# A change to a kernel

A Trainium2 kernel in Tile. Each change is traced through the code before it is run; then its result is given, and at the end why.

## The inputs

From the reference program:

~~~python
D_MODEL = 1024
BATCH = 1
SEQ = 2048
DEPTH = 1
N_MEM = 256
GRID_W = 64
HEAD_DIM = 128
D_MIX = 2 * D_MODEL
A_WIDTH = D_MIX // 2
A_HEADS = A_WIDTH // HEAD_DIM
A_KV_HEADS = A_HEADS // 4
A_GROUP = A_HEADS // A_KV_HEADS
A_KV_WIDTH = A_KV_HEADS * HEAD_DIM
Q_BLOCK = 128
ROPE_AXIS_DIM = HEAD_DIM // 2
ROPE_THETA = 10000.0
B_WIDTH = D_MIX // 4
B_HEADS = B_WIDTH // HEAD_DIM
B_QKV_WIDTH = 3 * B_WIDTH
N_DIR = 2
CONV_K = 5
CHUNK = 64
M_WIDTH = D_MIX // 4
M_HEADS = M_WIDTH // HEAD_DIM
IN_WIDTHS = (A_WIDTH, A_KV_WIDTH, A_KV_WIDTH, B_QKV_WIDTH, N_DIR * B_HEADS, N_DIR * B_HEADS, M_WIDTH, D_MIX)
IN_WIDTH = A_WIDTH + 2 * A_KV_WIDTH + B_QKV_WIDTH + 2 * N_DIR * B_HEADS + M_WIDTH + D_MIX
EPS = 1e-6
kernel_name = "hybrid_parallel_axialgqa_gdeltanet_memxattn"
_drawn_inputs = setup_inputs
def setup_inputs(seed: int = 0) -> dict:
    key = jax.random.key(seed)
    ks = jax.random.split(key, 16)
    f32 = jnp.float32
    nrm = lambda k, shp: jax.random.normal(k, shp, f32)
    dt = jnp.exp(jax.random.uniform(ks[8], (DEPTH, N_DIR, B_HEADS), f32, np.log(1e-3), np.log(1e-1)))
    return {
        "x": nrm(ks[0], (BATCH, SEQ, D_MODEL)),
        "mem": nrm(ks[1], (BATCH, N_MEM, D_MODEL)),
        "norm_pre_w": 1.0 + 0.02 * nrm(ks[2], (DEPTH, D_MODEL)),
        "w_in": nrm(ks[3], (DEPTH, D_MODEL, IN_WIDTH)) * D_MODEL ** -0.5,
        "q_norm_w": 1.0 + 0.02 * nrm(ks[4], (DEPTH, HEAD_DIM)),
        "k_norm_w": 1.0 + 0.02 * nrm(ks[5], (DEPTH, HEAD_DIM)),
        "conv_w": nrm(ks[6], (DEPTH, CONV_K, B_QKV_WIDTH)) * CONV_K ** -0.5,
        "a_log": jnp.log(jax.random.uniform(ks[7], (DEPTH, N_DIR, B_HEADS), f32, 1.0, 16.0)),
        "dt_bias": dt + jnp.log(-jnp.expm1(-dt)),
        "delta_norm_w": 1.0 + 0.02 * nrm(ks[9], (DEPTH, HEAD_DIM)),
        "mem_norm_w": 1.0 + 0.02 * nrm(ks[10], (DEPTH, D_MODEL)),
        "w_mem_kv": nrm(ks[11], (DEPTH, D_MODEL, 2 * M_WIDTH)) * D_MODEL ** -0.5,
        "w_out": nrm(ks[12], (DEPTH, D_MIX, D_MODEL)) * D_MIX ** -0.5,
        "norm_post_w": 1.0 + 0.02 * nrm(ks[13], (DEPTH, D_MODEL)),
    }
def setup_inputs(seed=0):
    import zlib
    import numpy as np
    out = dict(_drawn_inputs(seed))
    spreads = {}
    factors = {'q_norm_w': 8.0,
     'k_norm_w': 8.0,
     'delta_norm_w': 3.708,
     'mem_norm_w': 8.0,
     'norm_post_w': 3.878}
    for name, (base, spread) in spreads.items():
        noise = np.random.default_rng([zlib.crc32(name.encode()), seed]).standard_normal(out[name].shape)
        drawn = base * np.exp(spread * noise) if base else spread * noise
        out[name] = __import__('jax').numpy.asarray(drawn.astype(out[name].dtype))
    for name, factor in factors.items():
        out[name] = (out[name] * factor).astype(out[name].dtype)
    return out
~~~

## The kernel

This version passes the check below. Parts that the changes do not touch are left out, as marked.

~~~python
import math
from contextlib import ExitStack
import numpy as np
import concourse.bass as bass
import concourse.tile as tile
from concourse import mybir
from concourse._compat import with_exitstack
from concourse.masks import make_identity
# ... lines 9 to 14 stand in the diff
AX = mybir.AxisListType
PSUM = bass.MemoryType.PSUM
DRAM = bass.MemoryType.DRAM
S = 2048
D = 1024
NMEM = 256
EPS = 1e-6
SCALE = 128.0 ** -0.5
# ... lines 23 to 28 stand in the diff
    nc = tc.nc
    class Engine:
        def __init__(self, engine):
            self.engine, self.pinned = engine, False
        def __getattr__(self, name):
# ... lines 34 to 40 left out
    V, G, A, T = (Engine(e) for e in (nc.vector, nc.gpsimd, nc.scalar, nc.tensor))
# ... lines 42 to 44 left out
    def dma(to, of):
        if to.dtype == F32R:
            to, of = to.bitcast(F32), of.bitcast(F32)
        nc.sync.dma_start(to, of)
    def wdma(to, of):
        if to.dtype == F32R:
            to, of = to.bitcast(F32), of.bitcast(F32)
        nc.gpsimd.dma_start(to, of)
    const = ctx.enter_context(tc.tile_pool(name="const", bufs=1))
# ... lines 54 to 65 stand in the diff
    NI_d = scratch("NI", [2, 2, TB, 128, 2, 2, 128])
    FT_d = scratch("FT", [4, 2, 2, TB, 4, 32, 32])
    O_d = [scratch(f"Od{i}", [2, TB, 128, 2, 128]) for i in range(2)]
    ident = const.tile([128, 128], F32, name="ident")
    make_identity(nc, ident)
    identb = const.tile([128, 128], BF16, name="identb")
    V.tensor_copy(identb, ident)
    ones = const.tile([128, 128], F32, name="ones")
    V.memset(ones, 1.0)
    tri = const.tile([128, 2, 128], F32, name="tri")
    dma(tri, t["tri"])
    convw = const.tile([128, 12, 5], F32, name="convw")
    for k in range(5):
        dma(convw[:, :, k], t["conv_w"][0, k].rearrange("(c p) -> p c", p=128))
    V.tensor_scalar(convw, convw, 0.5, None, op0=ALU.mult)
    wd = const.tile([128, 1], F32, name="wd")
    dma(wd, t["delta_norm_w"].rearrange("o d -> d o"))
    V.tensor_scalar(wd, wd, 0.5, None, op0=ALU.mult)
    alog = const.tile([128, 8], F32, name="alog")
    dma(alog, t["a_log"].rearrange("o a b -> o (a b)").to_broadcast([128, 8]))
    dtb = const.tile([128, 8], F32, name="dtb")
# ... lines 87 to 92 stand in the diff
        V.tensor_scalar(x, ss, scale, eps, op0=ALU.mult, op1=ALU.add)
        V.tensor_scalar(y.bitcast(I32), x.bitcast(I32), -0.5, 1597463007.0, op0=ALU.mult, op1=ALU.add)
        for i in range(3):
            V.scalar_tensor_tensor(u, y, -0.5, y, op0=ALU.mult, op1=ALU.mult)
            V.tensor_tensor(u, u, x, op=ALU.mult)
            V.scalar_tensor_tensor(y, u, 1.5, y, op0=ALU.add, op1=ALU.mult)
        if post is not None:
            V.tensor_scalar(y, y, post, None, op0=ALU.mult)
    def load_w(pool, src, n, raw_shape, eng_lo, raws=2):
        raw = pool.tile(raw_shape, F32, tag="wraw", name="wraw", bufs=raws)
        for ap_to, ap_from in src(raw):
            wdma(ap_to, ap_from)
        hi = pool.tile(raw_shape, F32R, tag="whl", name="whi", bufs=n)
        lo = pool.tile(raw_shape, F32R, tag="whl", name="wlo", bufs=n)
        A.copy(hi, raw)
# ... lines 108 to 114 stand in the diff
    def tp_ps(name, shape=(128, 512)):
        return ps1.tile(list(shape), F32, tag="tp", name=name, bufs=4)
    hT = []
    def split_evac(ps, hi, lo, scale=None):
        if scale is None:
            A.copy(hi, ps)
            V.tensor_tensor(lo, ps, hi.bitcast(F32), op=ALU.subtract)
# ... lines 122 to 127 stand in the diff
            for wt, ht in ((hi[:, kc], 0), (hi[:, kc], 1), (lo[:, kc], 0)):
                T.matmul(ps, wt, hT[tb4][ht][:, kc, :], start=(n == 0), stop=(n == 3 * KC - 1))
                n += 1
                if n < 3 * KC:
                    yield
    w12 = ExitStack()
    wpool = w12.enter_context(tc.tile_pool(name="w12", bufs=1))
    def load_group(segs):
        width = sum(n for _, n in segs)
        res = []
        for half in range(2):
            def src(raw):
# ... lines 140 to 143 left out
            hi, lo = load_w(wpool, src, 6, [128, 4, width], G)
            res.append((hi, lo))
        return res
    def tok_proj(ps, wg, tb):
        hh, hl = hT[tb // 4]
        sl = slice((tb % 4) * 128, (tb % 4) * 128 + 128)
        n = 0
        for kc in range(KC):
            hi, lo = wg[kc // 4]
# ... lines 153 to 155 left out
    with tc.tile_pool(name="s0", bufs=1) as p:
# ... lines 157 to 172 left out
        mTt = hpool.tile([128, 2, KC, NMEM], F32R, tag="B16", name="mT", bufs=8)
# ... lines 174 to 183 left out
        for j in range(2):
            sl = slice(j * 128, j * 128 + 128)
            turned(scaled(xs[j], wmem, rst[:, j:j + 1], f"m{j}"), mT[0][:, :, sl], mT[1][:, :, sl], f"m{j}")
        dma(wpre, t["norm_pre_w"].to_broadcast([128, D]))
        def mem_group(g):
            wg = []
            for half in range(2):
                def src(raw):
# ... lines 192 to 194 left out
            for u in range(2):
                sl = slice(u * 128, u * 128 + 128)
                n = 0
                for kc in range(KC):
                    hi, lo = wg[kc // 4]
                    k = kc % 4
                    for i, (m_, w_) in enumerate(((0, hi), (1, hi), (0, lo))):
                        st, sp = (n == 0), (n == 3 * KC - 1)
                        if g < 2:
                            T.matmul(ps[:, u, :], w_[:, k, sl], mT[m_][:, kc, :], start=st, stop=sp)
# ... lines 205 to 218 stand in the diff
        wav = load_group([(1280, 256), (3072, 16)])
        hs = {}
        def tok_norm(tb):
            ss = p.tile([128, 2], F32, tag="ss", name=f"ss{tb}", bufs=2)
            rst = p.tile([128, 2], F32, tag="rst", name=f"rst{tb}", bufs=2)
            xs = []
            for j in range(2):
                xt = p.tile([128, D], F32, tag="x", name=f"x{tb + j}", bufs=3)
                dma(xt, t["x"][0, (tb + j) * 128:(tb + j + 1) * 128, :])
                row_stats(xt, ss[:, j:j + 1], f"x{tb + j}")
                xs.append(xt)
            rsqrt(p, rst, ss, [128, 2], 1.0 / D, EPS)
            for j in range(2):
                hs[tb + j] = scaled(xs[j], wpre, rst[:, j:j + 1], f"{tb + j}")
        def tok_turn(tb):
            sl = slice((tb % 4) * 128, (tb % 4) * 128 + 128)
            turned(hs.pop(tb), hT[tb // 4][0][:, :, sl], hT[tb // 4][1][:, :, sl], f"{tb}")
        def av_proj(tb):
# ... lines 237 to 254 stand in the diff
            sq = p.tile([128, 4, 2, 128], F32, tag="sq", name=f"sq{nm}")
            ss = p.tile([128, 8], F32, tag="ss", name=f"ss{nm}", bufs=2)
            rst = p.tile([128, 8], F32, tag="rst", name=f"rst{nm}", bufs=2)
            A.activation(sq, qr, AF.Square)
            V.tensor_reduce(ss, sq.rearrange("p a h d -> p (a h) d"), axis=AX.X, op=ALU.add)
            t1 = p.tile([128, 4, 2, 128], F32, tag="sq", name=f"t1{nm}")
            t2 = p.tile([128, 4, 2, 128], F32, tag="t2", name=f"t2{nm}")
            cb = ct[:, 4 * b:4 * b + 4, :].unsqueeze(2).to_broadcast([128, 4, 2, 128])
            for h in range(2):
# ... lines 264 to 266 left out
                for s_ in range(2):
                    G.tensor_tensor(t5[:, :, :, s_, :], q5[:, :, :, 1 - s_, :], s5[:, :, :, s_, :], op=ALU.mult)
            V.tensor_tensor(t1, qr, cb, op=ALU.mult)
            rsqrt(p, rst, ss, [128, 8], 1.0 / 128, EPS, post)
            V.tensor_tensor(t1, t1, t2, op=ALU.add)
            V.tensor_tensor(qr, t1, rst.rearrange("p (a h) -> p a h", h=2).unsqueeze(3).to_broadcast([128, 4, 2, 128]), op=ALU.mult)
        def qk_turn(nm, b, qr, which, g):
            for h in range(2):
# ... lines 275 to 287 stand in the diff
            st = p.tile([128, TB, 128], F32, tag="st", name=f"st{which}")
            wb = p.tile([128, 2, 128], F32, tag="wb", name=f"wb{which}")
            dma(ct, t["cos"].rearrange("(b p) d -> p b d", p=128))
            dma(st, t["sin"].rearrange("(b p) d -> p b d", p=128))
            dma(wb[:, 0, :], nw.to_broadcast([128, 128]))
            nv = nw.rearrange("o (a s d) -> o a s d", a=2, s=2)
            wv = wb[:, 1, :].rearrange("p (a s d) -> p a s d", a=2, s=2)
            for s_ in range(2):
                dma(wv[:, :, s_, :], nv[:, :, 1 - s_, :].to_broadcast([128, 2, 32]))
# ... lines 297 to 316 left out
    with tc.tile_pool(name="s2", bufs=1) as p:
# ... lines 318 to 341 left out
            th = p.tile([128, 512], F32, tag="th", name=f"th{ch}_{b}", bufs=2)
# ... lines 343 to 345 left out
        def b_turn(ch, b):
            kind, hd = ch // 4, ch % 4
            hp, hh = hd // 2, hd % 2
# ... lines 349 to 360 left out
            pt = tp_ps(f"bt{ch}_{b}", (128, 4, 128))
# ... lines 362 to 377 left out
        def b_back(ch, b):
            if (ch, b) not in kts_:
                return
            kt = kts_.pop((ch, b))
            hp, hh = (ch % 4) // 2, ch % 2
            pt = tp_ps(f"bu{ch}_{b}", (128, 4, 128))
            for j in range(4):
                T.transpose(pt[:, j, :], kt[:, j, :], ident)
# ... lines 386 to 393 stand in the diff
    w12.close()
# ... lines 395 to 408 stand in the diff
            A.activation(th, ps, AF.Tanh, scale=0.5)
            go = zp.tile([128, 512], F32, tag="go", name=f"zg{ct}_{b}", bufs=2)
            V.scalar_tensor_tensor(go, th, 1.0, ps, op0=ALU.add, op1=ALU.mult)
            wdma(gate_d[ct, :, b * 512:(b + 1) * 512], go)
            yield
    def mq_units(h):
        hi, lo = load_cols(3088 + 128 * h)
        for b in range(4):
            ps = mm_ps(f"mq{h}_{b}")
            yield from chan_proj(ps, hi, lo, b)
            mh = zp.tile([128, 512], F32R, tag="th", name=f"mqh{h}_{b}", bufs=2)
            ml = zp.tile([128, 512], F32R, tag="go", name=f"mql{h}_{b}", bufs=2)
            split_evac(ps, mh, ml, SCALE)
            wdma(mqT_d[0][h, :, b * 512:(b + 1) * 512], mh)
            wdma(mqT_d[1][h, :, b * 512:(b + 1) * 512], ml)
            yield
    def all_units():
        for ct in range(8, 12):
# ... lines 427 to 434 stand in the diff
            next(fill_units, None)
    pin(T)
    fill(FILL[0])
    def bulk(name):
        return bp.tile([128, 2, 4, TB], F32, tag=name, name=name)
    maskb = bp.tile([128, 2, 2, 128], BF16, name="maskb")
    for d in range(2):
        for h in range(2):
            V.tensor_scalar(maskb[:, d, h, :], tri[:, d, :], BIG, -BIG, op0=ALU.mult, op1=ALU.add)
    gg, ngc, gam, ngam, tail, egl, beta = (bulk(n) for n in ("gg", "ngc", "gam", "ngam", "tail", "egl", "beta"))
    with tc.tile_pool(name="s3g", bufs=1) as p:
# ... lines 446 to 453 left out
        V.tensor_tensor(ax, ax, xa, op=ALU.min)
        A.activation(u, ax, AF.Exp)
        V.tensor_scalar(s_, u, 2.0, None, op0=ALU.add)
        V.reciprocal(s_, s_)
        V.tensor_tensor(s_, s_, u, op=ALU.mult)
        V.tensor_tensor(s2, s_, s_, op=ALU.mult)
# ... lines 460 to 463 left out
        V.tensor_tensor(acc, acc, s_, op=ALU.mult)
        V.scalar_tensor_tensor(acc, xa, 0.0, acc, op0=ALU.max, op1=ALU.add)
# ... lines 466 to 475 left out
        V.tensor_tensor(ax, ax, bx, op=ALU.min)
        A.activation(u, ax, AF.Exp)
        V.tensor_scalar(u, u, 1.0, None, op0=ALU.add)
        V.reciprocal(u, u)
        V.tensor_scalar(ax, bx, 0.0, None, op0=ALU.min)
        A.activation(s_, ax, AF.Exp)
        V.tensor_tensor(beta, u, s_, op=ALU.mult)
# ... lines 483 to 496 left out
    with tc.tile_pool(name="s3a", bufs=1) as p:
# ... lines 498 to 548 left out
    with tc.tile_pool(name="s3b", bufs=1) as p:
# ... lines 550 to 680 left out
        def finish(hp, oss):
            rs = p.tile([128, 2, TB], F32, tag="ors", name=f"ors{hp}")
            hs = slice(2 * hp, 2 * hp + 2)
# ... lines 684 to 686 left out
            for c in range(0, TB, 2):
                oi = p.tile([128, 2, 2, 128], F32, tag="fi", name=f"fi{hp}_{c}")
                ga = p.tile([128, 2, 256], F32, tag="ga", name=f"ga{hp}_{c}")
# ... lines 690 to 695 left out
                pt = tp_ps(f"ot{hp}_{c}", (128, 2, 256))
# ... lines 697 to 702 left out
        done = iter(())
        for hp in range(2):
# ... lines 705 to 707 left out
            for _ in range(4):
                next(inv)
                fill(FILL[6])
            for s in range(TB):
                inv1 = inverse(hp, s + 1) if s + 1 < TB else iter(())
                next(inv1, None)
                step(hp, s, St, oss, inv, inv1, lambda: next(done, None))
                inv = inv1
            done = finish(hp, oss)
# ... lines 717 to 889 stand in the diff
            rsqrt(p, rs, ss, [128, 1], 1.0 / D, EPS)
# ... lines 891 to 918 stand in the diff
_INS = ["x", "mem", "norm_pre_w", "w_in", "q_norm_w", "k_norm_w", "conv_w", "a_log", "dt_bias",
        "delta_norm_w", "mem_norm_w", "w_mem_kv", "w_out", "norm_post_w"]
def _tables():
    inv = np.float32(10000.0) ** (-np.arange(0, 64, 2, dtype=np.float32) / np.float32(64))
    tok = np.arange(S)
    row = (tok // 64).astype(np.float32)[:, None] * inv.astype(np.float32)
    col = (tok % 64).astype(np.float32)[:, None] * inv.astype(np.float32)
    cos = np.concatenate([np.cos(row), np.cos(row), np.cos(col), np.cos(col)], axis=1).astype(np.float32)
    sin = np.concatenate([-np.sin(row), np.sin(row), -np.sin(col), np.sin(col)], axis=1).astype(np.float32)
# ... lines 928 to 943 left out
~~~

## The check

Each version is built for the chip and then run in the instruction-level simulator with its race detector on. The run must end, and the outputs must be finite and agree with the reference within bounds. A version can fail by a data race, a semaphore race, a deadlock, NaN or inf, wrong values, a read of memory that it has not written, or a refusal by the build. The simulator fills memory that was never written with NaN and refuses most reads of bytes that still belong to an earlier tile. Tile gives a tile its slot at its first write; tiles of one tag take their slots in the order in which the code first writes them, while other ready work may be reordered; a deadlock over slots is found when the kernel is built. The race detector takes semaphore waits and drains, with what follows from them, as order. Queue order serves between TensorE's matmuls and transposes, except in the row-tile case below; on another engine it does not order a compute instruction's write after an earlier compute instruction's read, whatever the distance. It also counts as data races, when nothing orders them, two engines on one PSUM bank and 32-partition quadrant, reads included; two matmuls from different row tiles of one tiling mode into one bank and quadrant; and two Pool instructions in which different Q7 cores both read or both write the same 16 partitions, the cores being counted from each operand's start partition. A wait on an engine's compute instruction covers its earlier compute instructions. Most reads of SBUF or PSUM bytes last written under another tensor's name are refused, padding included.

## Change 1, to the kernel above

~~~diff
--- before.py
+++ after.py
@@ -9,6 +9,7 @@
 F32 = mybir.dt.float32
 F32R = mybir.dt.float32r
 BF16 = mybir.dt.bfloat16
+F16 = mybir.dt.float16
 I32 = mybir.dt.int32
 AF = mybir.ActivationFunctionType
 ALU = mybir.AluOpType
@@ -23,6 +24,7 @@
 TB = S // 128
 KC = D // 128
 BIG = 1e30
+QW = 256
 FILL = (72, 2, 300, 6, 8, 4, 12)
 @with_exitstack
 def hybrid_layer(ctx: ExitStack, tc: tile.TileContext, t: dict, out, dbg=None):
@@ -54,12 +56,13 @@
     dr = ctx.enter_context(tc.tile_pool(name="dr", bufs=1, space=DRAM))
     def scratch(name, shape, dt=F32):
         return dr.tile(shape, dt, name=name)
-    qT_d = [scratch(f"qT{i}", [8, 128, S], F32R) for i in range(2)]
-    kT_d = [scratch(f"kT{i}", [2, 128, S], F32R) for i in range(2)]
-    v_d = [scratch(f"v{i}", [S, 256], F32R) for i in range(2)]
+    qT_d = scratch("qT", [8, 128, 2, S], F32R)
+    kT_d = scratch("kT", [2, 128, 2, S], F32R)
+    v_d = scratch("v", [TB, 128, 256])
+    v16_d = scratch("v16", [128, 2, TB, 256], F16)
     mqT_d = [scratch(f"mqT{i}", [4, 128, S], F32R) for i in range(2)]
     mkT_d = [scratch(f"mkT{i}", [128, 4, NMEM], F32R) for i in range(2)]
-    mv_d = [scratch(f"mv{i}", [128, 2, 512], F32R) for i in range(2)]
+    mv16_d = scratch("mv16", [128, 2, 2, 512], F16)
     gate_d = scratch("gate", [16, 128, S])
     mix_d = scratch("mix", [16, 128, S])
     bx_d = scratch("bx", [2, TB, 128, 4, 2, 128])
@@ -87,6 +90,9 @@
     dma(dtb, t["dt_bias"].rearrange("o a b -> o (a b)").to_broadcast([128, 8]))
     ab = const.tile([128, TB, 16], F32, name="ab")
     ssq = const.tile([128, 4, TB], F32, name="ssq")
+    vmax = const.tile([128, TB], F32, name="vmax")
+    mvmax = const.tile([128, 2], F32, name="mvmax")
+    vs, vcs, mvs, mvcs = (const.tile([128, 1], F32, name=n) for n in ("vs", "vcs", "mvs", "mvcs"))
     def rsqrt(pool, y, ss, shape, scale, eps, post=None):
         x = pool.tile(shape, F32, tag="rs_x", name="rs_x")
         u = pool.tile(shape, F32, tag="rs_u", name="rs_u")
@@ -108,7 +114,7 @@
         eng_lo.tensor_tensor(lo, raw, hi.bitcast(F32), op=ALU.subtract)
         return hi, lo
     p1 = ExitStack()
-    hpool = p1.enter_context(tc.tile_pool(name="hT", bufs=1))
+    hpool = ctx.enter_context(tc.tile_pool(name="hT", bufs=1))
     ps1 = p1.enter_context(tc.tile_pool(name="ps1", bufs=1, space=PSUM))
     def mm_ps(name, shape=(128, 512)):
         return ps1.tile(list(shape), F32, tag="mm", name=name, bufs=4)
@@ -122,6 +128,19 @@
         else:
             A.activation(hi, ps, AF.Copy, scale=scale)
             V.scalar_tensor_tensor(lo, ps, scale, hi.bitcast(F32), op0=ALU.mult, op1=ALU.subtract)
+    def pow2_scale(mx, s, cs, name):
+        m = const.tile([128, 2], F32, tag="p2m", name=f"p2m{name}")
+        e = const.tile([128, 1], I32, tag="p2e", name=f"p2e{name}")
+        V.tensor_reduce(m[:, 0:1], mx, axis=AX.X, op=ALU.max)
+        ps = tp_ps(f"p2{name}", (128, 130))
+        T.transpose(ps[0:1, 0:128], m[:, 0:1], ident)
+        V.tensor_reduce(m[0:1, 1:2], ps[0:1, 0:128], axis=AX.X, op=ALU.max)
+        V.tensor_scalar(m[0:1, 1:2], m[0:1, 1:2], 2.0 ** -90, None, op0=ALU.max)
+        T.matmul(ps[:, 129:130], ones[0:1, :], m[0:1, 1:2], start=True, stop=True)
+        V.tensor_copy(m[:, 0:1], ps[:, 129:130])
+        V.tensor_scalar(e, m[:, 0:1].bitcast(I32), 0x7f800000, None, op0=ALU.bitwise_and)
+        V.tensor_scalar(s.bitcast(I32), e, -1.0, float(268 << 23), op0=ALU.mult, op1=ALU.add)
+        V.tensor_scalar(cs.bitcast(I32), e, 1.0, -float(30 << 23), op0=ALU.mult, op1=ALU.add)
     def chan_proj(ps, hi, lo, tb4):
         n = 0
         for kc in range(KC):
@@ -205,14 +224,16 @@
                         else:
                             T.matmul(ps[:, u, :], mT[m_][:, kc, sl], w_[:, k, :], start=st, stop=sp)
                         n += 1
+            if g >= 2:
+                A.copy(mvt[:, :, (g - 2) * 256:(g - 1) * 256], ps)
+                V.tensor_reduce(mvmax[:, g - 2:g - 1], ps, axis=AX.XY, op=ALU.max, apply_absolute_value=True)
+                return
             hi = p.tile([128, 2, 256], F32R, tag="mo", name=f"moh{g}", bufs=1)
             lo = p.tile([128, 2, 256], F32R, tag="mo2", name=f"mol{g}", bufs=1)
             split_evac(ps, hi, lo)
             for i, x_ in enumerate((hi, lo)):
-                if g < 2:
-                    dma(mkT_d[i][:, 2 * g:2 * g + 2, :], x_)
-                else:
-                    dma(mv_d[i][:, :, (g - 2) * 256:(g - 1) * 256], x_)
+                dma(mkT_d[i][:, 2 * g:2 * g + 2, :], x_)
+        mvt = p.tile([128, 2, 512], F32, tag="mvt", name="mvt")
         for g in range(4):
             mem_group(g)
         hT.extend([hpool.tile([128, KC, 512], F32R, tag="B16", name=f"hT{i}_{b}", bufs=8) for i in range(2)] for b in range(4))
@@ -237,18 +258,26 @@
             ps = mm_ps(f"av{tb}")
             tok_proj(ps[:, 0:272], wav, tb)
             A.copy(ab[:, tb, :], ps[:, 256:272])
-            vh = p.tile([128, 256], F32R, tag="vh", name=f"vh{tb}", bufs=2)
-            vl = p.tile([128, 256], F32R, tag="vl", name=f"vl{tb}", bufs=2)
-            split_evac(ps[:, 0:256], vh, vl)
-            dma(v_d[0][tb * 128:(tb + 1) * 128, :], vh)
-            dma(v_d[1][tb * 128:(tb + 1) * 128, :], vl)
+            vt = p.tile([128, 256], F32, tag="vt", name=f"vt{tb}", bufs=2)
+            A.copy(vt, ps[:, 0:256])
+            V.tensor_reduce(vmax[:, tb:tb + 1], ps[:, 0:256], axis=AX.X, op=ALU.max, apply_absolute_value=True)
+            dma(v_d[tb], vt)
+        def mem_values():
+            pow2_scale(mvmax, mvs, mvcs, "mv")
+            mv16 = p.tile([128, 2, 2, 512], F16, tag="h", name="mv16", bufs=3)
+            A.activation(mv16[:, 0], mvt, AF.Copy, scale=mvs)
+            V.scalar_tensor_tensor(mv16[:, 1], mvt, mvs, mv16[:, 0], op0=ALU.mult, op1=ALU.subtract)
+            dma(mv16_d, mv16)
         for i in range(TB + 4):
+            if i == 6:
+                mem_values()
             if i < TB and i % 2 == 0:
                 tok_norm(i)
             if 0 <= i - 2 < TB:
                 tok_turn(i - 2)
             if 0 <= i - 4 < TB:
                 av_proj(i - 4)
+    pow2_scale(vmax, vs, vcs, "v")
     with tc.tile_pool(name="s1", bufs=1) as p:
         pending = []
         def rotate(nm, b, qr, ct, st, post):
@@ -275,13 +304,11 @@
                 pt = tp_ps(f"qt{nm}_{h}", (128, 4, 128))
                 for j in range(4):
                     T.transpose(pt[:, j, :], qr[:, j, h, :], ident)
-                hi = p.tile([128, 4, 128], F32R, tag="qhi", name=f"qhi{nm}_{h}", bufs=2)
-                lo = p.tile([128, 4, 128], F32R, tag="qlo", name=f"qlo{nm}_{h}", bufs=2)
-                split_evac(pt, hi, lo)
+                qo = p.tile([128, 2, 4, 128], F32R, tag="qo", name=f"qo{nm}_{h}", bufs=2)
+                split_evac(pt, qo[:, 0], qo[:, 1])
                 dst = (kT_d if which == 0 else qT_d)
                 hh = h if which == 0 else 2 * g + h
-                for i, x_ in enumerate((hi, lo)):
-                    dma(dst[i][hh, :, b * 512:(b + 1) * 512], x_.rearrange("p a b -> p (a b)"))
+                dma(dst[hh, :, :, b * 512:(b + 1) * 512], qo.rearrange("p i a b -> p i (a b)"))
         for which in range(2):
             nw = t["k_norm_w"] if which == 0 else t["q_norm_w"]
             ct = p.tile([128, TB, 128], F32, tag="ct", name=f"ct{which}")
@@ -386,8 +413,22 @@
             ku = p.tile([128, 4, 128], F32, tag="ku", name=f"ku{ch}_{b}")
             A.copy(ku, pt)
             dma(bx(hp, b, 0, hh), ku)
+        v32s, v16s = {}, {}
+        def v_split(tb, k):
+            if k == 0:
+                v32s[tb] = p.tile([128, 256], F32, tag="v32", name=f"v32_{tb}")
+                dma(v32s[tb], v_d[tb])
+                v16s[tb] = p.tile([128, 2, 256], F16, tag="v16", name=f"v16_{tb}")
+            elif k == 1:
+                A.activation(v16s[tb][:, 0], v32s[tb], AF.Copy, scale=vs)
+            else:
+                v = v16s.pop(tb)
+                V.scalar_tensor_tensor(v[:, 1], v32s.pop(tb), vs, v[:, 0], op0=ALU.mult, op1=ALU.subtract)
+                dma(v16_d[:, :, tb, :], v)
         slots = [(ch, b) for ch in range(12) for b in range(4)]
         for n in range(len(slots) + 6):
+            if n < 3 * TB:
+                v_split(n // 3, n % 3)
             for lag, f in ((0, b_proj), (2, b_conv), (4, b_turn), (6, b_back)):
                 if 0 <= n - lag < len(slots):
                     f(*slots[n - lag])
@@ -395,14 +436,17 @@
     p3 = ExitStack()
     wp = p3.enter_context(tc.tile_pool(name="w3", bufs=1))
     zp = p3.enter_context(tc.tile_pool(name="zp", bufs=1))
-    bp = p3.enter_context(tc.tile_pool(name="bp", bufs=1))
+    p4 = ExitStack()
+    bp = p4.enter_context(tc.tile_pool(name="bp", bufs=1))
     def load_cols(c0):
         def src(raw):
             yield raw, t["w_in"][0, :, c0:c0 + 128].rearrange("(k p) c -> p k c", p=128)
         return load_w(wp, src, 4, [128, KC, 128], G, 1)
-    def z_units(ct):
-        hi, lo = load_cols(3600 + 128 * ct)
-        for b in range(4):
+    def z_units(ct, bs=range(4), w={}):
+        if bs[0] == 0:
+            w[ct] = load_cols(3600 + 128 * ct)
+        hi, lo = w[ct]
+        for b in bs:
             ps = mm_ps(f"z{ct}_{b}")
             yield from chan_proj(ps, hi, lo, b)
             th = zp.tile([128, 512], F32, tag="th", name=f"zt{ct}_{b}", bufs=2)
@@ -427,8 +471,34 @@
             yield from z_units(ct)
         for h in range(4):
             yield from mq_units(h)
-        for ct in list(range(8)) + list(range(12, 16)):
+        for ct in list(range(8)) + [12, 13]:
             yield from z_units(ct)
+        for ct, bs in ((14, (0, 1)), (15, (0, 1))):
+            yield from z_units(ct, bs)
+        attention_loads()
+        for ct, bs in ((14, (2,)), (15, (2,)), (14, (3,)), (15, (3,))):
+            yield from z_units(ct, bs)
+    def slot(name, shape, dt=F32R):
+        return hpool.tile(shape, dt, tag="B16", name=name, bufs=8)
+    at = {}
+    def attention_loads():
+        kts = [slot("K0", [128, 2, S])]
+        at["q0"] = load_q("a0_0", 0, 0)
+        for k in range(4):
+            dma(kts[0][:, :, k * 512:(k + 1) * 512], kT_d[0, :, :, k * 512:(k + 1) * 512])
+        mt = slot("M", [128, 2, 2, 4, NMEM])
+        kts.append(slot("K1", [128, 2, S]))
+        at["PT"] = [slot(f"PT{i}", [128, 2, 2, 16, 128], F16) for i in range(3)]
+        at["v"] = slot("V", [128, 2, TB, 256], F16)
+        dma(at["v"], v16_d)
+        for i in range(2):
+            dma(mt[:, i, 0], mkT_d[i])
+        dma(kts[1], kT_d[1])
+        at["k"], at["m"] = kts, mt
+    def load_q(nm, h, q0):
+        q = zp.tile([128, 2, QW], F32R, tag="th", name=f"q{nm}", bufs=2)
+        dma(q, qT_d[h, :, :, q0:q0 + QW])
+        return q
     fill_units = all_units()
     def fill(n):
         for _ in range(n):
@@ -717,173 +787,236 @@
         for _ in done:
             fill(FILL[6])
     fill(2000)
-    p3.close()
+    p4.close()
     p1.close()
     pin(T, A, V)
-    with ExitStack() as es:
-        p = es.enter_context(tc.tile_pool(name="at", bufs=1))
-        ps2 = es.enter_context(tc.tile_pool(name="ps2", bufs=1, space=PSUM))
-        QW = 256
-        class Block:
-            def __init__(self, u, qb):
-                self.u, self.qb, self.ns = u, qb, u["ns"]
-                self.nm, self.w = f"{u['nm']}_{qb}", 512 // self.ns
-                self.banks = []
-            def score(self, k):
-                u, ns, nm = self.u, self.ns, self.nm
+    ps2 = ctx.enter_context(tc.tile_pool(name="ps2", bufs=1, space=PSUM))
+    p5 = ExitStack()
+    p = p5.enter_context(tc.tile_pool(name="at", bufs=1))
+    kts, vt, mt, PT = at["k"], at["v"], at["m"], at["PT"]
+    mv = wp.tile([128, 2, 2, 512], F16, tag="whl", name="mv16", bufs=4)
+    dma(mv, mv16_d)
+    DVE_KEYS = 1536
+    def pair_ps(name):
+        return ps2.tile([128, 2, 512], F32, tag="s", name=name, bufs=3)
+    class Block:
+        def __init__(self, u, qb):
+            self.u, self.qb, self.nm = u, qb, f"{u['nm']}_{qb}"
+            self.halves = []
+        def score(self, k, j):
+            u, nm = self.u, self.nm
+            if j == 0:
+                self.halves.append(pair_ps(f"s{nm}_{k}"))
+            ps = self.halves[k]
+            parts = ((0, 0), (0, 1), (1, 0))
+            if u["mem"]:
+                for g in range(2):
+                    for n, (a, b) in enumerate(parts):
+                        T.matmul(ps[:, j, g * 256:(g + 1) * 256], mt[:, a, 1, 2 * j + g, k * 128:(k + 1) * 128], mt[:, b, 0, 2 * j + g, :],
+                                 start=(n == 0), stop=(n == 2))
+            else:
+                o = (2 * k + j) * 512
+                for n, (a, b) in enumerate(parts):
+                    T.matmul(ps[:, j, :], u["q"][:, a, self.qb * 128:(self.qb + 1) * 128], u["k"][:, b, o:o + 512], start=(n == 0), stop=(n == 2))
+        def top(self, k):
+            ps = self.halves[k]
+            if self.u["mem"]:
                 if k == 0:
-                    self.mx = p.tile([128, 4, ns], F32, tag=f"mx{ns}", name=f"mx{nm}", bufs=3)
-                    if ns == 1:
-                        self.nmx = p.tile([128, 1], F32, tag="nmx", name=f"nmx{nm}", bufs=3)
-                ps = ps2.tile([128, ns, self.w], F32, tag="s", name=f"s{nm}_{k}", bufs=5)
-                for g in range(ns):
-                    for n, (a, b) in enumerate(((0, 0), (0, 1), (1, 0))):
-                        T.matmul(ps[:, g], u["q"](a, self.qb, k, g), u["k"](b, k, g), start=(n == 0), stop=(n == 2))
-                V.tensor_reduce(self.mx[:, k], ps, axis=AX.X, op=ALU.max, negate=(ns > 1))
-                self.banks.append(ps)
-                if k == 3 and ns == 1:
-                    V.tensor_reduce(self.nmx, self.mx[:, :, 0], axis=AX.X, op=ALU.max, negate=True)
-            def expo(self, k):
-                ns, nm = self.ns, self.nm
+                    self.mx = p.tile([128, 2, 4], F32, tag="mxm", name=f"mx{self.nm}", bufs=2)
+                V.tensor_reduce(self.mx[:, k], ps.rearrange("p a (g c) -> p (a g) c", g=2), axis=AX.X, op=ALU.max, negate=True)
+                return
+            if k == 0:
+                self.mx = p.tile([128, 3], F32, tag="mx", name=f"mx{self.nm}", bufs=3)
+            V.tensor_reduce(self.mx[:, k:k + 1], ps.rearrange("p a c -> p (a c)"), axis=AX.X, op=ALU.max)
+            if k == 1:
+                V.tensor_reduce(self.mx[:, 2:3], self.mx[:, 0:2], axis=AX.X, op=ALU.max, negate=True)
+        def expo(self, k):
+            if k == 0:
+                self.P = p.tile([128, 2, 1024], F32, tag="P", name=f"P{self.nm}", bufs=3)
+            ps = self.halves[k]
+            if self.u["mem"]:
                 if k == 0:
-                    self.sm = p.tile([128, 4, ns], F32, tag=f"sm{ns}", name=f"sm{nm}", bufs=3)
-                    self.P = p.tile([128, 4, ns, self.w], F32, tag="P", name=f"P{nm}", bufs=3)
-                for g in range(ns):
-                    A.activation(self.P[:, k, g], self.banks[k][:, g], AF.Exp, bias=self.nmx if ns == 1 else self.mx[:, k, g:g + 1],
-                                 accum_out=self.sm[:, k, g:g + 1])
-                if k == 3:
-                    if ns == 1:
-                        self.rv = p.tile([128, 1], F32, tag="rv", name=f"rv{nm}", bufs=3)
-                        V.tensor_reduce(self.rv, self.sm[:, :, 0], axis=AX.X, op=ALU.add)
-                        V.reciprocal(self.rv, self.rv)
-                    else:
-                        V.reciprocal(self.sm, self.sm)
-            def scale(self, k):
-                ns = self.ns
-                r = self.rv.to_broadcast([128, self.w]).unsqueeze(1) if ns == 1 else self.sm[:, k].unsqueeze(2).to_broadcast([128, ns, self.w])
-                G.tensor_tensor(self.P[:, k], self.P[:, k], r, op=ALU.mult)
-            def turn(self, k):
-                u, nm = self.u, self.nm
-                if k == 0 and self.qb == 0:
-                    u["PT"] = [p.tile([128, 16 // self.ns, QW], F32R, tag=f"PT{i}{self.ns}", name=f"PT{i}{u['nm']}", bufs=3 - self.ns) for i in range(2)]
-                P = self.P[:, k].rearrange("p g w -> p (g w)")
-                pt = ps2.tile([128, 4, 128], F32, tag="tp", name=f"pt{nm}_{k}", bufs=2)
-                for j in range(4):
-                    T.transpose(pt[:, j, :], P[:, j * 128:(j + 1) * 128], ident)
-                kb, qb = (k, self.qb) if self.ns == 1 else (k % 2, k // 2)
-                dst = [u["PT"][i][:, 4 * kb:4 * kb + 4, qb * 128:(qb + 1) * 128] for i in range(2)]
-                A.copy(dst[0], pt)
-                V.tensor_tensor(dst[1], pt, dst[0].bitcast(F32), op=ALU.subtract)
-        def value(u):
-            q0 = u["q0"]
-            for ct, kbs, val in u["out"]:
-                nm = f"{u['nm']}_{ct}"
-                ga = p.tile([128, QW], F32, tag="ga", name=f"ga{nm}", bufs=2)
-                dma(ga, gate_d[ct, :, q0:q0 + QW])
-                po = ps2.tile([128, 512], F32, tag="pv", name=f"pv{nm}")
-                n, last = 0, 3 * len(kbs) - 1
-                for i, kb in enumerate(kbs):
-                    for vi, pi in ((0, 0), (0, 1), (1, 0)):
-                        T.matmul(po[:, 0:QW], val(vi, i), u["PT"][pi][:, kb, :], start=(n == 0), stop=(n == last))
-                        n += 1
-                    if i == len(kbs) - 1:
-                        ot = p.tile([128, QW], F32, tag="ot", name=f"ot{nm}", bufs=2)
-                        V.scalar_tensor_tensor(ot, po[:, 0:QW], 0.5, ga, op0=ALU.mult, op1=ALU.mult)
-                        dma(mix_d[ct, :, q0:q0 + QW], ot)
-                    if i % 2:
-                        yield
-        def load_q(u):
-            nm, src, hs, q0 = u["nm"], u["src"], u["heads"], u["q0"]
-            n = len(hs)
-            qt = [p.tile([128, n, QW], F32R, tag=f"q{i}{n}", name=f"q{i}{nm}", bufs=2 if n == 1 else 1) for i in range(2)]
+                    self.sm = p.tile([128, 2, 4], F32, tag="smm", name=f"sm{self.nm}", bufs=2)
+                for g in range(4):
+                    A.activation(self.P[:, k, g * 256:(g + 1) * 256], ps[:, g // 2, (g % 2) * 256:(g % 2) * 256 + 256], AF.Exp,
+                                 bias=self.mx[:, k, g:g + 1], accum_out=self.sm[:, k, g:g + 1])
+                return
+            if k == 0:
+                self.sm = p.tile([128, 3], F32, tag="sm", name=f"sm{self.nm}", bufs=3)
+            A.activation(self.P[:, k], ps.rearrange("p a c -> p (a c)"), AF.Exp, bias=self.mx[:, 2:3], accum_out=self.sm[:, k:k + 1])
+        def total(self):
+            sm = self.sm
+            if self.u["mem"]:
+                V.tensor_scalar(sm, sm, 2.0 ** -15, None, op0=ALU.mult)
+                V.reciprocal(sm, sm)
+                for k in range(2):
+                    P4 = self.P[:, k].rearrange("p (g c) -> p g c", g=4)
+                    G.tensor_tensor(P4, P4, sm[:, k].unsqueeze(2).to_broadcast([128, 4, 256]), op=ALU.mult)
+                return
+            V.tensor_scalar(sm[:, 2:3], sm[:, 0:1], sm[:, 1:2], 2.0 ** -15, op0=ALU.add, op1=ALU.mult)
+            V.reciprocal(sm[:, 2:3], sm[:, 2:3])
+        def high(self):
+            hl = self.hl = p.tile([128, 2, S], F16, tag="hl", name=f"hl{self.nm}", bufs=2)
+            P = self.P.rearrange("p a c -> p (a c)")
+            if self.u["mem"]:
+                A.copy(hl[:, 0], P)
+            else:
+                A.activation(hl[:, 0], P, AF.Copy, scale=self.sm[:, 2:3])
+            self.pt = PT[self.u["n"] % 3][:, self.qb]
+            nc.sync.dma_start_transpose(self.pt[:, 0], hl[:, 0])
+        def low(self):
+            hl, n = self.hl, DVE_KEYS
+            P = self.P.rearrange("p a c -> p (a c)")
+            if self.u["mem"]:
+                V.tensor_tensor(hl[:, 1], P, hl[:, 0], op=ALU.subtract)
+            else:
+                r = self.sm[:, 2:3]
+                G.tensor_tensor(P[:, n:], P[:, n:], r.to_broadcast([128, S - n]), op=ALU.mult)
+                G.tensor_tensor(hl[:, 1, n:], P[:, n:], hl[:, 0, n:], op=ALU.subtract)
+                V.scalar_tensor_tensor(hl[:, 1, :n], P[:, :n], r, hl[:, 0, :n], op0=ALU.mult, op1=ALU.subtract)
+            nc.sync.dma_start_transpose(self.pt[:, 1], hl[:, 1])
+    def value(u):
+        q0, nm, pt = u["q0"], u["nm"], PT[u["n"] % 3]
+        if u["mem"]:
+            ga = wp.tile([128, 4, QW], F32, tag="whl", name=f"ga{nm}", bufs=4)
+            to = gate_d[12:16, :, q0:q0 + QW].rearrange("h p q -> p h q"), mix_d[12:16, :, q0:q0 + QW].rearrange("h p q -> p h q")
+            pt = pt[:, 0].rearrange("p i (b h k) q -> p i b h k q", b=2, h=4)
+            outs = [([(mv[:, :, kb, m * 128:(m + 1) * 128], pt[:, :, :, m, kb, :]) for kb in range(2)], ga[:, m], mvcs) for m in range(4)]
+        else:
+            h = u["h"]
+            ga = zp.tile([128, QW], F32, tag="go", name=f"ga{nm}", bufs=2)
+            to = gate_d[h, :, q0:q0 + QW], mix_d[h, :, q0:q0 + QW]
+            kv = slice((h // 4) * 128, (h // 4) * 128 + 128)
+            outs = [([(vt[:, :, kb, kv], pt[:, :, :, kb, :].rearrange("p b i q -> p i b q")) for kb in range(16)], ga, vcs)]
+        dma(ga, to[0])
+        for m, (prods, g, cs) in enumerate(outs):
+            po = ps2.tile([128, 2, 256], F32, tag="pv", name=f"pv{nm}_{m}", bufs=2)
+            n, last = 0, 3 * len(prods) - 1
+            for i, (v, x) in enumerate(prods):
+                for vi, pi in ((0, 0), (0, 1), (1, 0)):
+                    T.matmul(po[:, 0].rearrange("p (b q) -> p b q", b=2), v[:, vi], x[:, pi], start=(n == 0), stop=(n == last))
+                    n += 1
+                if i == len(prods) - 1:
+                    V.scalar_tensor_tensor(g, po[:, 0], cs, g, op0=ALU.mult, op1=ALU.mult)
+                    if m == len(outs) - 1:
+                        dma(to[1], ga)
+                if i % 2:
+                    yield
+    units = []
+    for n in range(64):
+        h, q0 = n // 8, (n % 8) * QW
+        units.append(dict(nm=f"a{h}_{q0}", mem=False, h=h, q0=q0, k=kts[h // 4]))
+        if n % 4 == 3 and n < 32:
+            q0 = (n // 4) * QW
+            units.append(dict(nm=f"m{q0}", mem=True, q0=q0))
+    for n, u in enumerate(units):
+        u["n"] = n
+    blocks = [Block(u, qb) for u in units for qb in range(1 if u["mem"] else 2)]
+    values = []
+    def value_slot():
+        while values:
+            if next(values[0], 0) is None:
+                return
+            values.pop(0)
+    def load_unit(u):
+        if u["mem"]:
             for i in range(2):
-                dma(qt[i], src[i][hs[0]:hs[0] + n, :, q0:q0 + QW].rearrange("h d q -> d h q"))
-            if n == 1:
-                u["q"] = lambda a, qb, k, g: qt[a][:, 0, qb * 128:(qb + 1) * 128]
-            else:
-                u["q"] = lambda a, qb, k, g: qt[a][:, 2 * (k % 2) + g, (k // 2) * 128:(k // 2) * 128 + 128]
-        vt = [p.tile([128, TB, 256], F32R, tag=f"V{i}", name=f"V{i}") for i in range(2)]
-        kts = [[p.tile([128, S], F32R, tag=f"K{i}{kv}", name=f"K{i}{kv}") for i in range(2)] for kv in range(2)]
-        for k in range(4):
-            for i in range(2):
-                dma(kts[0][i][:, k * 512:(k + 1) * 512], kT_d[i][0, :, k * 512:(k + 1) * 512])
-        for i in range(2):
-            dma(vt[i], v_d[i].rearrange("(b p) d -> p b d", p=128))
-        mk = [p.tile([128, 4, NMEM], F32R, tag=f"mk{i}", name=f"mk{i}") for i in range(2)]
-        mv = [p.tile([128, 2, 512], F32R, tag=f"mv{i}", name=f"mv{i}") for i in range(2)]
-        for i in range(2):
-            dma(mk[i], mkT_d[i])
-            dma(mv[i], mv_d[i])
-        for i in range(2):
-            dma(kts[1][i], kT_d[i][1])
-        units = []
-        for h in range(8):
-            kv = h // 4
-            for q0 in range(0, S, QW):
-                units.append(dict(nm=f"a{h}_{q0}", nqb=2, ns=1, q0=q0, src=qT_d, heads=[h],
-                                  k=lambda b, k, g, kv=kv: kts[kv][b][:, k * 512:(k + 1) * 512],
-                                  out=[(h, range(16), lambda i, kb, kv=kv: vt[i][:, kb, kv * 128:(kv + 1) * 128])]))
-            q0 = h * QW
-            units.append(dict(nm=f"m{q0}", nqb=1, ns=2, q0=q0, src=mqT_d, heads=[0, 1, 2, 3],
-                              k=lambda b, k, g: mk[b][:, 2 * (k % 2) + g, :],
-                              out=[(12 + m, (2 * m, 2 * m + 1), lambda i, kb, m=m: mv[i][:, kb, m * 128:(m + 1) * 128]) for m in range(4)]))
-        blocks = [Block(u, qb) for u in units for qb in range(u["nqb"])]
-        values = []
-        def value_slot():
-            while values:
-                if next(values[0], 0) is None:
-                    return
-                values.pop(0)
-        for i in range(len(blocks) + 4):
-            def at(lag):
-                return blocks[i - lag] if 0 <= i - lag < len(blocks) else None
-            new, ex, sc, tu = at(0), at(1), at(2), at(3)
-            if new and new.qb == 0:
-                load_q(new.u)
-            for k in range(4):
+                dma(mt[:, i, 1], mqT_d[i][:, :, u["q0"]:u["q0"] + QW].rearrange("h d q -> d h q"))
+        else:
+            u["q"] = at.pop("q0", None) or load_q(u["nm"], u["h"], u["q0"])
+    wo, mhl, first = [], [], []
+    def load_wo(kc, pool, raws, eng):
+        raw = pool.tile([128, D], F32, tag="wraw", name=f"wor{kc}", bufs=raws)
+        dma(raw, t["w_out"][0, kc * 128:(kc + 1) * 128, :])
+        hi, lo = (wo[kc // 4][i][:, kc % 4] for i in range(2))
+        A.copy(hi, raw)
+        eng.tensor_tensor(lo, raw, hi.bitcast(F32), op=ALU.subtract)
+    def load_mix(tb, kcs, m, raw, eng):
+        k0, k1 = kcs
+        raw = raw[:, 0:(k1 - k0) * 128].rearrange("p (k c) -> p k c", c=128)
+        dma(raw, mix_d[k0:k1, :, tb * 128:(tb + 1) * 128].rearrange("k p c -> p k c"))
+        A.copy(m[:, 0], raw)
+        eng.tensor_tensor(m[:, 1], raw, m[:, 0].bitcast(F32), op=ALU.subtract)
+    def out_mm(ps, m, k, w, kc, hf):
+        for i, (m_, w_) in enumerate(((0, 0), (0, 1), (1, 0))):
+            T.matmul(ps[:, hf, :], m[:, m_, k, :], w[w_][:, kc % 4, hf * 512:(hf + 1) * 512], start=(kc == 0 and i == 0), stop=(kc == 15 and i == 2))
+    early = []
+    def prefetch(n):
+        if n == 44:
+            wo.append([slot(f"wo{i}_0", [128, 4, D]) for i in range(2)])
+            mhl.append(slot("mhl0", [128, 2, 16, 128]))
+        if n in (44, 46, 48, 50):
+            load_wo((n - 44) // 2, wp, 1, G)
+        if n in (52, 54, 56):
+            tb = (n - 52) // 2
+            early.append(wp.tile([128, 2, 4, 128], F32R, tag="whl", name=f"me{tb}", bufs=4))
+            load_mix(tb, (0, 4), early[tb], wp.tile([128, D], F32, tag="wraw", name=f"mer{tb}", bufs=1), G)
+        if n in (66, 68):
+            k0 = 4 if n == 66 else 8
+            for k in (k0, k0 + 4) if n == 68 else (k0,):
+                load_mix(0, (k, k + 4), mhl[0][:, :, k:k + 4, :], wp.tile([128, D], F32, tag="wraw", name=f"mr0_{k}", bufs=1), G)
+    def fillers():
+        for tb in range(3):
+            first.append(pair_ps(f"o{tb}"))
+            for kc in range(4):
+                for hf in range(2):
+                    out_mm(first[tb], early[tb], kc, wo[0], kc, hf)
+                    yield
+    filler = fillers()
+    load_unit(units[0])
+    for i in range(len(blocks) + 4):
+        def lag(n):
+            return blocks[i - n] if 0 <= i - n < len(blocks) else None
+        new, ex, sp = lag(0), lag(1), lag(2)
+        if new and new.qb == 0:
+            prefetch(new.u["n"])
+            if new.u["n"] + 1 < len(units):
+                load_unit(units[new.u["n"] + 1])
+        if i == len(blocks):
+            wo.append([slot(f"wo{j}_1", [128, 4, D]) for j in range(2)])
+        if i > len(blocks):
+            load_wo(i - len(blocks) + 3, wp, 1, G)
+        for k in range(2):
+            if ex:
+                ex.expo(k)
+            if new:
+                for j in range(2):
+                    new.score(k, j)
+                new.top(k)
+            if k == 1:
                 if ex:
-                    ex.expo(k)
-                if new:
-                    new.score(k)
-                if sc:
-                    sc.scale(k)
-                if tu:
-                    tu.turn(k)
-                value_slot()
-            if tu and tu.qb == tu.u["nqb"] - 1:
-                values.append(value(tu.u))
-        while values:
+                    ex.total()
+                if sp:
+                    sp.high()
+                    sp.low()
+            if not new:
+                for _ in range(3):
+                    next(filler, None)
             value_slot()
+            value_slot()
+        done = lag(3)
+        if done and done.qb == (0 if done.u["mem"] else 1):
+            values.append(value(done.u))
+    while values:
+        value_slot()
+    for _ in filler:
+        pass
+    p5.close()
+    p3.close()
     pin()
     with ExitStack() as es:
         p = es.enter_context(tc.tile_pool(name="op", bufs=1))
-        ps3 = es.enter_context(tc.tile_pool(name="ps3", bufs=1, space=PSUM))
-        wo = [[p.tile([128, 4, D], F32R, tag="wo", name=f"wo{i}_{k}", bufs=8) for i in range(2)] for k in range(4)]
-        mx = {}
-        def load_wo(kc):
-            raw = p.tile([128, D], F32, tag="wraw", name=f"wor{kc}", bufs=2)
-            dma(raw, t["w_out"][0, kc * 128:(kc + 1) * 128, :])
-            hi, lo = (wo[kc // 4][i][:, kc % 4] for i in range(2))
-            A.copy(hi, raw)
-            (G if kc % 3 == 2 else V).tensor_tensor(lo, raw, hi.bitcast(F32), op=ALU.subtract)
-        def load_mix(tb):
-            sl = slice(tb * 128, tb * 128 + 128)
-            mr = p.tile([128, 16, 128], F32, tag="mr", name=f"mr{tb}", bufs=2)
-            dma(mr, mix_d[:, :, sl].rearrange("k p c -> p k c"))
-            mh = p.tile([128, 16, 128], F32R, tag="mh", name=f"mh{tb}", bufs=2)
-            ml = p.tile([128, 16, 128], F32R, tag="ml", name=f"ml{tb}", bufs=2)
-            A.copy(mh, mr)
-            V.tensor_tensor(ml, mr, mh.bitcast(F32), op=ALU.subtract)
-            mx[tb] = (mh, ml)
-        def out_mm(ps, tb, kc, hf):
-            w, (mh, ml) = wo[kc // 4], mx[tb]
-            for i, (m_, w_) in enumerate(((mh, w[0]), (mh, w[1]), (ml, w[0]))):
-                T.matmul(ps[:, hf, :], m_[:, kc, :], w_[:, kc % 4, hf * 512:(hf + 1) * 512], start=(kc == 0 and i == 0), stop=(kc == 15 and i == 2))
+        mhl.append(slot("mhl1", [128, 2, 16, 128]))
+        wo.append([slot(f"wo{i}_2", [128, 4, D]) for i in range(2)])
+        wo.append([p.tile([128, 4, D], F32R, name=f"wo{i}_3") for i in range(2)])
+        def load_rows(tb, k0=0):
+            m = mhl[tb % 2]
+            load_mix(tb, (k0, 16), m[:, :, k0:, :], p.tile([128, 2048], F32, tag="mr", name=f"mr{tb}"), V)
         def finish(ps, tb):
             sl = slice(tb * 128, tb * 128 + 128)
             xt = p.tile([128, D], F32, tag="x", name=f"rx{tb}", bufs=2)
             dma(xt, t["x"][0, sl, :])
-            ot = p.tile([128, 2, 512], F32, tag="wraw", name=f"ot{tb}", bufs=2)
+            ot = p.tile([128, 2, 512], F32, tag="ot", name=f"ot{tb}", bufs=2)
             ss = p.tile([128, 1], F32, tag="ss", name=f"pss{tb}", bufs=2)
             rs = p.tile([128, 1], F32, tag="rs", name=f"prs{tb}", bufs=2)
             A.activation(ot, ps, AF.Square, accum_out=ss)
@@ -891,28 +1024,24 @@
             V.scalar_tensor_tensor(ot, ps, rs, wpost.rearrange("p (a b) -> p a b", a=2), op0=ALU.mult, op1=ALU.mult)
             V.tensor_tensor(xt, xt, ot.rearrange("p a b -> p (a b)"), op=ALU.add)
             dma(out[0, sl, :], xt)
-        def out_ps(tb):
-            return ps3.tile([128, 2, 512], F32, tag="o", name=f"o{tb}", bufs=3)
-        load_mix(0)
-        load_wo(0)
-        load_mix(1)
-        first = [out_ps(0), out_ps(1)]
-        for kc in range(16):
-            if kc:
-                load_wo(kc)
+        load_rows(1, 4)
+        wpost = p.tile([128, D], F32, tag="wpost", name="wpost")
+        for kc in range(4, 16):
+            if kc > 7:
+                load_wo(kc, p, 3, G if kc % 3 == 2 else V)
             for tb in range(2):
                 for hf in range(2):
-                    out_mm(first[tb], tb, kc, hf)
-        wpost = p.tile([128, D], F32, tag="wpost", name="wpost")
+                    out_mm(first[tb], mhl[tb], kc, wo[kc // 4], kc, hf)
         dma(wpost, t["norm_post_w"].to_broadcast([128, D]))
         for tb in range(2):
             finish(first[tb], tb)
         for tb in range(2, TB):
-            load_mix(tb)
-            ps = out_ps(tb)
+            k0 = 4 if tb == 2 else 0
+            load_rows(tb, k0)
+            ps = first[2] if tb == 2 else pair_ps(f"o{tb}")
             for hf in range(2):
-                for kc in range(16):
-                    out_mm(ps, tb, kc, hf)
+                for kc in range(k0, 16):
+                    out_mm(ps, mhl[tb % 2], kc, wo[kc // 4], kc, hf)
             finish(ps, tb)
     if dbg is not None:
         dbg(locals())
~~~

### Trace

1. Hunks in order.
   - F16 and `QW = 256` are added.
   - DRAM scratch is merged: `qT_d`, `kT_d`, `v_d`, and new `v16_d`, `mv16_d` in fp16.
   - Const gains `vmax`, `mvmax` and four `[128,1]` scales.
   - `hpool` moves to `ctx`, and `pow2_scale` appears (tag "tp" PSUM, tags p2m and p2e).
   - Memory values go to `mvt`, then `mv16` on tag "h"; tokens' values go to `vt`, then `v_d`.
   - `qo` replaces qhi and qlo. `v_split` is added in s2.
   - `bp` moves to `p4`; `z_units` takes block lists; `attention_loads` puts K0, K1, M, V, PT on tag B16.
   - Attention is rewritten with fp16 P, DMA transposes, `prefetch` and `fillers`. The output projection takes preloaded `wo`, `mhl` and `early`.

2. `pow2_scale` numbers. For a maximum with biased exponent E, `s` has exponent 268-E and `cs` has E-30. With E = 129, s = 2^12, so values lie in [2^14, 2^15), below fp16's limit. The product s·cs is 2^-16; P carries 2^15, leaving the needed 0.5. E is at least 37 by `2.0 ** -90`, so (268-E) stays below 256 and (E-30) positive. The integers are multiples of 2^23, so the fp32 ALU is exact on them. The immediate of `bitwise_and` is a raw pattern in bit-vector mode by the Trainium skill's page on DVE scalar operands.

3. Does the transpose in `pow2_scale` clash with the matmul in its bank? Nothing accumulates there. The max is read from `ps[0:1, 0:128]`, and its result feeds the matmul, so the second write follows the read by data.

4. Slot "h" at i = 6: h4 and h5 are live, and `mv16` needs the release of h3, read by `tok_turn(3)` at i = 5. `mv16` is 2·2·512·2 = 4096 bytes and is released by its DMA. No waiting circle is visible in the printed lines.

5. `v_split`: n runs 0 to 47, with tb = n//3 from 0 to 15, all within 54 trips. Step k = 2 reads what k = 0 and k = 1 wrote, and `vs` is written right after s0. Every `v16_d[:, :, tb, :]` is covered before `dma(at["v"], v16_d)`.

6. B16 sizes: K is 2·2048·4, V is 2·16·256·2, M is 2·2·4·256·4, PT is 2·2·16·128·2, wo is 4·1024·4 and mhl is 2·16·128·4. Each is 16384 bytes. `attention_loads` runs after the last use of `hT[0]` and `hT[1]` by z14 and z15, so four slots serve K0, V, M, K1. PT0 to PT2 follow after `hT[2]` and `hT[3]`. At unit 44 wo0_0, wo1_0 and mhl0 need three slots: the eighth, K0's and M's. Memory units end at index 39 and K0's heads at 38, so these slots come free.

7. PSUM in attention: "s" takes 2 banks · 3 and "pv" 1 bank · 2, which is 8. `po[:, 0]` is 256 fp32, within one bank.

8. Which unit writes which part of `mix_d`? Units number 64 + 8 = 72. Heads 0 to 3 and the memory units occupy 0 to 39. Head 7 starts at 56 + 8 = 64, so unit 64 is a7_0, which covers `mix_d[7, :, 0:256]`.

9. `early` at units 52, 54, 56 reads heads 0 to 3 of row blocks 0, 1, 2. Those heads were finished by unit 38, so their writes come earlier in the code.

10. Does `prefetch(66)` come after head 7's first write? It calls `load_mix(0, (4, 8), ...)`, which reads `mix_d[4:8, :, 0:128]`. Blocks before unit 64 number 56·2 + 8 = 120, so unit 64 is blocks 120 and 121, unit 65 is 122 and 123, and unit 66 starts at 124. `prefetch(new.u["n"])` runs at the top of trip 124. `values.append(value(done.u))` for unit 64 runs at the end of trip 124, since `done = lag(3)` is block 121. Its `dma(to[1], ga)` is emitted only in trips 125 and 126.
   So the load of `mix_d[7, :, 0:128]` stands before the only store of those bytes. Tile takes dependencies in code order, so the store is held after the load as a write after a read. The load takes bytes of a scratch tensor that nothing has written. Heads 4 to 6 are done by unit 63; only head 7 is short.

11. `prefetch(68)` reads k = 8 to 15 for row block 0; these come from the delta part's `finish` and memory unit 7, both well before. `load_rows(1, 4)` comes after `while values`, so its rows are complete.

12. Who loads each kc of `w_out`? `prefetch` at 44, 46, 48, 50 loads kc = 0, 1, 2, 3. The main loop is `range(len(blocks) + 4)`, with 136 blocks, so i ends at 139. `if i > len(blocks): load_wo(i - len(blocks) + 3, ...)` gives i = 137 → 4, 138 → 5, 139 → 6. After the loop, `if kc > 7: load_wo(...)` gives 8 to 15. No call gives kc = 7.
   Yet `out_mm(first[tb], mhl[tb], kc, wo[kc // 4], kc, hf)` at kc = 7 reads `wo[1][0][:, 3]` and `wo[1][1][:, 3]`. Those 4096 bytes per partition in each tile were last written under K1, PT or another earlier occupant of the B16 slots. The check refuses such a read.

13. Could a left-out line supply either? The diff prints old lines 717 to 889 and 891 to 918 whole, and `wo` first exists in them. `mix_d[7]` is a head output of `value`, also printed; the left-out delta lines come before attention and use the names of their own channels. Line 890 is an rsqrt.

14. Remaining places: filler count is 3·4·2 = 24, and they use `early` and `wo[0]` only, both written by unit 56. The DMA transposes all issue from `nc.sync`, so one stream transposes. `V` subtracting fp16 `hl` from fp32 P has legal SBUF operands.

15. Two faults hold on every schedule. The first met in time is the load of `mix_d[7, :, 0:128]` at unit 66 before any write; the second is the never-loaded kc = 7 quarter of the second weight pair, a stale-tile read. Both are reads of bytes not written under that name. NaN further on would be a consequence, and the build has no printed reason to refuse. The forecast is a failure by reading unwritten memory.

Verdict before the run: it reads memory that it has not written, or goes out of bounds (chance of passing: 3 in 100).

### Result

The version produced NaN or inf.

~~~text
NonfiniteError: mix_70 has 16384 nan elements, 25%
~~~

## Trying a fix

Step 10 found it: in `mix_70`, the scratch `mix_d`, the unit 66 load covers 4·128·128 = 65536 elements, and head 7's unwritten 128·128 = 16384 are the reported 25%. Rows 12 to 15 can go first instead. Step 12's missing kc = 7 is mended too.

~~~diff
--- before.py
+++ after.py
@@ -953,5 +953,5 @@
             load_mix(tb, (0, 4), early[tb], wp.tile([128, D], F32, tag="wraw", name=f"mer{tb}", bufs=1), G)
         if n in (66, 68):
-            k0 = 4 if n == 66 else 8
+            k0 = 12 if n == 66 else 4
             for k in (k0, k0 + 4) if n == 68 else (k0,):
                 load_mix(0, (k, k + 4), mhl[0][:, :, k:k + 4, :], wp.tile([128, D], F32, tag="wraw", name=f"mr0_{k}", bufs=1), G)
@@ -1028,5 +1028,5 @@
         wpost = p.tile([128, D], F32, tag="wpost", name="wpost")
         for kc in range(4, 16):
-            if kc > 7:
+            if kc > 6:
                 load_wo(kc, p, 3, G if kc % 3 == 2 else V)
             for tb in range(2):
~~~

Unit 66 now loads rows 12 to 15, stored by the memory units long before. Unit 68 starts at trip 128 and loads rows 4 to 11, after a7_0's store in trip 126. `load_wo(7, p, 3, ...)` fills the last quarter of `wo[1]`. Tile sizes and slots stay as they were. The remaining risk is a race in the large rewrite that the NaN hid. Chance of passing: 86 in 100.

The patched version passed the check.

The patched version passed; it was not run on a chip. The patch cures the order fault, and the load of rows 4 to 7 now waits for their stores; unit 66 still loads one group of rows and unit 68 two. It gives up the earlier place of rows 4 to 7. Unit 67 would still be too early for row 7, since its `prefetch` would run at the top of trip 126 and the store is traced later in that trip. The kc = 7 hunk closes a gap plain in the code, but no run tested either hunk alone.

## Why change 1 failed

Tile takes dependencies in code order, so a load traced before the only store of its bytes never waits for that store; the store waits for the load. The simulator fills memory never written with NaN. The first rule is Tile's behaviour, the second the check's. Before the change every `load_mix` stood after the loop that empties `values`, and `load_wo` ran for all 16 indices.

A chip would be harmed: the code itself puts the load before the store, so row block 0 would take whatever those DRAM bytes held (not run).

The trace in hindsight. The forecast of failure and its first cause were right, but the kind was not: the run reports NaN, and at this load itself rather than "further on" as step 15 has it. Step 10 decided it, on trips 124 to 126. It is loose in "only in trips 125 and 126": the value is traced in both trips, but its one store comes with the eighth slot, in trip 126. Step 6 counts `mhl0` among the slots needed at unit 44; `slot("mhl0", ...)` is called there, but its first write, and so its slot, comes at unit 66. Step 11 is false in "memory unit 7": columns 0 to 127 of channels 12 to 15 come from `m0`, unit index 4, still well before unit 68. Step 12's second fault is real in the code, and the patched version mends it with `if kc > 6`; how the failing version would have ended there was not run. Step 4 rests partly on left-out lines, since `scaled` is not printed. The result settles which of the two faults is met first.

To carry over. When a load is moved ahead into a software-pipelined loop, compute the trip in which the last producer's store is traced, its lag and yields included, and compare it with the load's trip. When a sequence of loads is split between two loops, list every index and check that none is dropped at the join.
